# A change to a kernel

A Trainium2 kernel in raw Bass. Each change is traced through the code before it is run; then its result is given, and at the end why.

## The inputs

From the reference program:

~~~python
D_MODEL = 1024
BATCH = 1
SEQ = 256
DEPTH = 2
N_MIXERS = 2
CONV_WIDTH = 3
MLA_HEADS = 8
Q_LORA = 384
KV_LORA = 256
QK_NOPE = 128
QK_ROPE = 64
QK_HEAD = QK_NOPE + QK_ROPE
V_HEAD = 128
ROPE_THETA = 10000.0
ATTN_BLOCK = 128
PEER_HEADS = 8
PEER_KEYS = 128
PEER_EXPERTS = PEER_KEYS * PEER_KEYS
PEER_DKEY = 256
PEER_HALF = PEER_DKEY // 2
PEER_TOPK = 16
PEER_CHUNK = 128
NORM_EPS = 1e-6
kernel_name = "hybrid_shortconv_mla_peer_adaln"
_drawn_inputs = setup_inputs
def setup_inputs(seed: int = 0) -> dict:
    key = jax.random.key(seed)
    ks = jax.random.split(key, 24)
    f32 = jnp.float32
    n_conv = (DEPTH + N_MIXERS - 1) // N_MIXERS
    n_mla = DEPTH // N_MIXERS
    D = D_MODEL
    def nrm(k, shape, std):
        return jax.random.normal(k, shape, f32) * std
    def gain(k, shape):
        return 1.0 + 0.02 * jax.random.normal(k, shape, f32)
    x = jax.random.normal(ks[0], (BATCH, SEQ, D), f32)
    c = jax.random.normal(ks[1], (BATCH, D), f32)
    positions = jnp.broadcast_to(jnp.arange(SEQ, dtype=jnp.int32)[None, :], (BATCH, SEQ))
    return {
        "x": x,
        "c": c,
        "positions": positions,
        "tok_norm": gain(ks[2], (DEPTH, D)),
        "ch_norm": gain(ks[3], (DEPTH, D)),
        "ada_w": nrm(ks[4], (DEPTH, D, 6 * D), 0.5 * D ** -0.5),
        "ada_b": nrm(ks[5], (DEPTH, 6 * D), 0.02),
        "conv_in_w": nrm(ks[6], (n_conv, D, 3 * D), D ** -0.5),
        "conv_w": nrm(ks[7], (n_conv, CONV_WIDTH, D), CONV_WIDTH ** -0.5),
        "conv_out_w": nrm(ks[8], (n_conv, D, D), D ** -0.5),
        "mla_in_w": nrm(ks[9], (n_mla, D, Q_LORA + KV_LORA + QK_ROPE), D ** -0.5),
        "q_a_norm": gain(ks[10], (n_mla, Q_LORA)),
        "kv_a_norm": gain(ks[11], (n_mla, KV_LORA)),
        "q_b_w": nrm(ks[12], (n_mla, Q_LORA, MLA_HEADS * QK_HEAD), Q_LORA ** -0.5),
        "kv_b_w": nrm(ks[13], (n_mla, KV_LORA, MLA_HEADS * (QK_NOPE + V_HEAD)), KV_LORA ** -0.5),
        "q_norm": gain(ks[14], (n_mla, QK_HEAD)),
        "k_norm": gain(ks[15], (n_mla, QK_HEAD)),
        "mla_out_w": nrm(ks[16], (n_mla, MLA_HEADS * V_HEAD, D), (MLA_HEADS * V_HEAD) ** -0.5),
        "peer_q_w": nrm(ks[17], (DEPTH, D, PEER_HEADS * PEER_DKEY), D ** -0.5),
        "peer_subkeys": nrm(ks[18], (DEPTH, PEER_HEADS, 2, PEER_KEYS, PEER_HALF), PEER_HALF ** -0.5),
        "peer_u": nrm(ks[19], (DEPTH, PEER_EXPERTS, D), D ** -0.5),
        "peer_v": nrm(ks[20], (DEPTH, PEER_EXPERTS, D), 0.5),
    }
def setup_inputs(seed=0):
    import zlib
    import numpy as np
    out = dict(_drawn_inputs(seed))
    spreads = {}
    factors = {'tok_norm': 3.017,
     'ch_norm': 19.67,
     'q_a_norm': 8.0,
     'kv_a_norm': 8.0,
     'q_norm': 8.0,
     'k_norm': 8.0}
    for name, (base, spread) in spreads.items():
        noise = np.random.default_rng([zlib.crc32(name.encode()), seed]).standard_normal(out[name].shape)
        drawn = base * np.exp(spread * noise) if base else spread * noise
        out[name] = __import__('jax').numpy.asarray(drawn.astype(out[name].dtype))
    for name, factor in factors.items():
        out[name] = (out[name] * factor).astype(out[name].dtype)
    return out
~~~

## The kernel

This version passes the check below. Parts that the changes do not touch are left out, as marked.

~~~python
from contextlib import ExitStack
import numpy as np
import concourse.bass as bass
from concourse import mybir
F32 = mybir.dt.float32
F32R = mybir.dt.float32r
BF16 = mybir.dt.bfloat16
F16 = mybir.dt.float16
U32 = mybir.dt.uint32
I32 = mybir.dt.int32
ALU = mybir.AluOpType
ACT = mybir.ActivationFunctionType
AX = mybir.AxisListType
P = 128
D = 1024
KB = D // P
T = 256
TT = T // P
# ... lines 19 to 22 left out
KEYS, TOPK = 128, 16
# ... lines 24 to 27 left out
RAW = 4
HI, LO = 4, 2
HI_LEAD = HI - 1
ADA = 6
ADA_FIRST = 40
QUART = KEYS // 4
AHEAD = QUART
GT = 16
DUP = 4
# ... lines 37 to 58 left out
V_TOK, V_CH, V_ADAB, V_CONV, V_QA, V_KVA, V_QN, V_KN = 0, 16, 32, 128, 152, 155, 157, 160
V_N = 164
STAGES = [("conv_in", 24), ("conv_out", 8), ("sel0", 22), ("ahead0", 26), ("mix0", 192), ("last0", 32),
# ... lines 62 to 82 left out
def program(nc, xT_in, c_in, pos_in, vec_in, con_in, ada_in, pan_in, key_in, iota_in, u_in, v_in, out):
    ctx = ExitStack()
    with ctx:
        def sb(name, shape, dt=F32):
            return ctx.enter_context(nc.sbuf_tensor(name, shape, dt))
        def sem(name):
            return ctx.enter_context(nc.semaphore(name))
        xT = sb("xT", [P, KB * T])
        con = sb("con", [P, C_N])
        vec = sb("vec", [P, V_N])
# ... lines 93 to 96 left out
        gain = sb("gain", [P, KB])
        raw = sb("raw", [P, RAW, D])
        w_hi = sb("w_hi", [P, HI, D], F32R)
        w_lo = sb("w_lo", [P, LO, D], F32R)
# ... lines 101 to 104 left out
        arena = sb("arena", [P, 2 * QUART * T])
        ring_g = sb("ring_g", [P, AHEAD * T])
# ... lines 107 to 115 left out
        w32 = sb("w32", [P, 2 * T])
        wt_hi = sb("wt_hi", [P, 2, 2 * T], F32R)
        wt_lo = sb("wt_lo", [P, 2, 2 * T], F32R)
# ... lines 119 to 121 left out
        act32 = ring_g[:, 0:2048]
        s_sb = ring_g[:, 2048:3200].rearrange("p (e n) -> p e n", e=3)
        pT = ring_g[:, 3200:3968].rearrange("p (e n) -> p e n", e=2)
# ... lines 125 to 130 stand in the diff
        ada = arena[:, 10240:10240 + ADA * D].rearrange("p (a d) -> p a d", d=D)
        sq = arena[:, 0:2048]
        c_sb = arena[:, 2048:2048 + T]
# ... lines 134 to 144 left out
        conv_act = [[(w if k < KB // 2 else a)[:, k * T:(k + 1) * T] for k in range(KB)]
                    for w, a in zip(conv_first, (act_hi, act_lo))]
        kv_act = [[w[:, 0, k * T:(k + 1) * T] for k in range(KVB)] for w in (wt_hi, wt_lo)]
        norm_act = [[a[:, k * T:(k + 1) * T] for k in range(KB)] for a in (act_hi, act_lo)]
# ... lines 149 to 182 left out
        PAN = ps[0:2]
        STAT = ps[2]
# ... lines 185 to 187 left out
        YB = ps[2:6]
        GB = ps[6:8]
# ... lines 190 to 196 left out
        conv_sum = ps[7][:, T + 2:T + 14]
# ... lines 198 to 208 left out
        hi_done = sem("panel_hi_ready")
        lo_done = sem("panel_lo_ready")
        pan_done = sem("panel_multiplied")
        pair_lo_used = sem("lo_panel_of_pair_used")
        evac = {n: sem(f"evacuated_{n}") for n, _ in STAGES}
# ... lines 214 to 221 left out
        by_rstd = sem("x_by_rstd_ready")
        gains0 = sem("first_gains_ready")
# ... lines 224 to 233 left out
        norm_hi = sem("normalised_hi_ready")
        norm_ready = sem("normalised_split")
# ... lines 236 to 250 left out
        pan_read = [sem(f"bank_read{l}") for l in range(2)]
        lo_copied = sem("low_products_copied")
        u_summed = sem("products_summed")
# ... lines 254 to 259 stand in the diff
        yt_done = sem("y_transposed")
        yt_added = sem("y_added")
        conv_gated = sem("gated_convolution_ready")
        conv_hi = sem("gated_convolution_hi")
        conv_split = sem("gated_convolution_split")
# ... lines 265 to 292 left out
        o_hi = sem("head_output_hi")
        o_copied = sem("head_output_split")
        block = ctx.enter_context(nc.Block())
        def ring(stage, j, unroll=0, it=0):
            i = BASE[stage] + j
            step = unroll // RAW * 16
            return i % RAW, i % LO, it * step + 16 * (i // RAW + 1), it * unroll + (i + 1)
        @block.sync
        def _(sp):
# ... lines 302 to 308 left out
            def load_ada(n, row, slot):
                sp.wait_ge(ada_used, n + 1)
                sp.dma_start(ada[:, slot, :], ada_in[bass.ds(row, 1)].rearrange("o p n -> p (o n)")
                             ).then_inc(ada_landed[slot], 16)
            def load_experts(l):
                k0 = KEYS * l
# ... lines 315 to 335 left out
            load_ada(0, KB, 0)
            sp.dma_start(xT[:], xT_in).then_inc(s_const, 16)
            sp.dma_start(con[:, 0:C_MASK], con_in[:, 0:C_MASK]).then_inc(s_const, 16)
# ... lines 339 to 347 stand in the diff
            with sp.Fori(0, 2) as it:
                for b in range(4):
                    for j in range(3):
                        load_ada(it * 12 + (16 + 3 * b + j), it * 12 + (16 + 3 * b + j), (16 + 3 * b + j) % ADA)
# ... lines 352 to 371 left out
            for t in range(TT):
                for g in range(2):
                    sp.wait_ge(yt_added, 4 + 2 * t + g + 1)
                    part = lambda a: a.rearrange("p (k t) -> p k t", t=T)[:, 4 * g:4 * g + 4, t * P:(t + 1) * P]
                    sp.dma_start(part(out), part(xT[:])).then_inc(s_out, 16)
            sp.wait_ge(s_out, 64)
        @block.tensor
        def _(pe):
            def product(bank, slots, col0, kb, act0, acts=norm_act):
                for k in range(kb):
                    w = slice(col0 + k * P, col0 + (k + 1) * P)
                    pe.matmul(bank, w_hi[:, slots[0], w], acts[0][act0 + k], start=(k == 0), stop=False)
                    pe.matmul(bank, w_hi[:, slots[0], w], acts[1][act0 + k], start=False, stop=False)
                    last = pe.matmul(bank, w_lo[:, slots[1], w], acts[0][act0 + k], start=False, stop=(k == kb - 1))
                return last
            def wait_panel(stage, j, unroll=0, it=0):
# ... lines 388 to 395 stand in the diff
                            pe.wait_ge(hi, count + k + 1)
                        w = slice(k * P, (k + 1) * P)
                        pe.matmul(PAN[p][:, 0:T], w_hi[:, s[0], w], acts[0][k], start=(k == 0), stop=False)
                        mm = pe.matmul(PAN[p][:, 0:T], w_lo[:, s[1], w], acts[0][k], start=False, stop=False)
                    if k1 == KB:
                        mm.then_inc(pair_lo_used, 1)
            def pair_lo(lo, count, slots, acts):
                for p, s in enumerate(slots):
                    for k in range(KB):
                        if p == 0:
                            pe.wait_ge(lo, count + k + 1)
# ... lines 407 to 416 stand in the diff
            def token_square_sums(n, parts=1):
                for t in range(TT):
# ... lines 419 to 438 left out
            def busy(bank, count):
                for _ in range(count):
                    pe.matmul(bank[:], zero[:], zero[:].unsqueeze(1).broadcast_to([P, 4, P]), start=True, stop=True)
            def wait_split(stage, j, unroll, it):
                slot, lo_slot, _, n = ring(stage, j, unroll, it)
                pe.wait_ge(lo_done, n + RAW)
                return slot, lo_slot
            def wait_u(l, stage, j, unroll, it, nth):
                slots = wait_split(stage, j, unroll, it)
                pe.wait_ge(pan_read[l], nth)
                return slots
            def u_panel(l, stage, j, unroll, it, nth, bank):
                product(bank[:, 0:T], wait_u(l, stage, j, unroll, it, nth), 0, KB, 0).then_inc(pan_done, 1)
            def wide_u_panel(l, stage, j, unroll, it, nth, bank):
                slots = wait_split(stage, j, unroll, it)
                pe.wait_ge(pan_read[l], 2 + AHEAD + 16)
                pe.wait_ge(u_summed, nth)
                for k in range(KB):
                    w, a = slice(k * P, (k + 1) * P), slice(k * T, (k + 1) * T)
                    pe.matmul(bank[:, 0:2 * T], w_hi[:, slots[0], w], act_two[:, :, a], start=(k == 0), stop=False,
                              skip_group_check=True)
# ... lines 460 to 470 stand in the diff
            def v_panel(stage, j, unroll, it, par, e):
                slots = wait_split(stage, j, unroll, it)
                for t in range(TT):
                    mm = v_products(slots, par, e, t)
                mm.then_inc(pan_done, 1)
            def scatter_side(l, par, count):
                pe.wait_ge(hot_ready, count)
                pe.wait_ge(g_read, count + 1)
# ... lines 479 to 485 left out
            def scatter(l, par, count):
                pe.wait_ge(hot_ready, count)
                pe.wait_ge(g_read, count)
# ... lines 489 to 495 left out
            def peer(l):
# ... lines 497 to 502 left out
                def scores(i, h, p):
# ... lines 504 to 506 left out
                        mm = pe.matmul(SC[p][:, t * P:(t + 1) * P], q_sb[:, p, t * P:(t + 1) * P],
                                       keys[:, (2 * h + p) * KEYS:(2 * h + p + 1) * KEYS], start=True, stop=True)
# ... lines 509 to 515 stand in the diff
                        scores(i - 1, *divmod(SEARCH[i - 1][1], 2))
                busy(STAT, 18)
                def turn(t):
# ... lines 519 to 533 left out
                for q in range(3):
                    with pe.Fori(0, 8) as it:
                        for s in range(2):
                            j = 64 * q + 4 * s
                            wide_u_panel(l, f"mix{l}", j, 8, it, it * 4 + (96 * l + 32 * q + 2 * s + 1), PAN[0])
                            pe.wait_ge(wt_ready, it * 2 + (64 * l + 16 * q + s + 1))
# ... lines 540 to 543 left out
                with pe.Fori(0, 7) as it:
                    for s in range(2):
                        pe.wait_ge(wt_ready, it * 2 + (64 * l + 48 + s + 1))
                        v_panel(f"last{l}", 2 * s, 4, it, s, 0)
                        v_panel(f"last{l}", 2 * s + 1, 4, it, s, 1)
                pe.wait_ge(wt_ready, 64 * l + 48 + 14 + 1)
                for e in range(2):
                    v_panel(f"last{l}", e, 4, 7, 0, e)
                def turn_y(t):
                    for g in range(2):
                        pe.wait_ge(y_copied[g], TT * l + t + 1)
                        if t:
                            pe.wait_ge(yt_added, 4 * l + g + 1)
                        for k in range(4):
                            o = t * D + (4 * g + k) * P
                            mm = pe.transpose(GB[g][:, k * P:(k + 1) * P], yrow[:, o:o + P], ident)
                        mm.then_inc(yt_done, 1)
                pe.wait_ge(wt_ready, 64 * l + 48 + 14 + 2)
                slots = []
                for e in range(2):
# ... lines 564 to 575 stand in the diff
                for t in range(TT):
                    for k in range(k0, k0 + blocks):
                        mm = pe.matmul(STAT[:, 2 * n + t:2 * n + t + 1], sqn[:, k * T + t * P:k * T + (t + 1) * P], ones[:, 0:1],
                                       start=(k == k0), stop=(k == k0 + blocks - 1))
# ... lines 580 to 586 left out
            def attention():
                busy(SC[0], 3)
                token_square_sums(3, 2)
                busy(SC[0], 2)
                spread_rstd(3)
# ... lines 592 to 598 stand in the diff
                spread_latent_rstd(1)
                for j in range(4, 7):
                    pe.wait_ge(evac["mla_in"], j - 1)
                    in_panel(j, PAN[j % 2])
                def head_panel(stage, j, bank, width, kb, acts):
                    slots = wait_split(stage, j, 0, 0)
                    product(bank[:, 0:T], slots, 0, kb, 0, acts)
                    product(bank[:, T:2 * T], slots, width, kb, 0, acts).then_inc(pan_done, 1)
                hi_slots, lo_slots = zip(*[ring("v_b", k)[0:2] for k in range(KVB)])
                pe.wait_ge(act_ready, KVB)
                pe.wait_ge(evac["mla_in"], 6)
                for k in range(KVB):
                    pe.wait_ge(lo_done, ring("v_b", k)[3] + RAW)
# ... lines 612 to 619 left out
                    mm.then_inc(pan_done, 1)
# ... lines 621 to 674 left out
                pe.wait_ge(evac["q_b"], 1)
# ... lines 676 to 678 left out
                out_slots = []
                for i in range(HEADS + 3):
                    if i < HEADS:
# ... lines 682 to 686 left out
                        pe.wait_ge(evac["q_b"], h // 2 + 1)
                        pe.wait_ge(qz_ready, h + 1)
                        for t, (c0, c1) in enumerate(((0, P), (P, 3 * P))):
# ... lines 690 to 692 left out
                            for x in range(2):
                                z0 = (2 * h + x) * T + t * P
                                k0 = (2 * x + h // 4) * T
                                mm = pe.matmul(o, qz[:, z0:z0 + P], rot[:, k0:k0 + n], start=False, stop=(x == 1))
                        mm.then_inc(s_done, 1)
# ... lines 698 to 705 stand in the diff
                        h = i - 2
                        pe.wait_ge(p_norm, h + 1)
                        if h >= 2:
# ... lines 709 to 724 left out
                pair_lo(o_copied, 0, out_slots, norm_act)
                for j in range(2, 8):
                    full_panel("mla_out", j)
            pe.sem_inc(pan_done, HI)
# ... lines 729 to 742 stand in the diff
            attention()
            peer(1)
        @block.scalar
        def _(act):
            def split_hi(stage, j, unroll=0, it=0):
                slot, _, count, n = ring(stage, j, unroll, it)
                width = D if unroll else WIDTHS.get(BASE[stage] + j, D)
                act.wait_ge(landed[slot], count)
                act.wait_ge(pan_done, n)
                nc.scalar.copy(w_hi[:, slot, 0:width], raw[:, slot, 0:width]).then_inc(hi_done, 1)
            def split_act(n, c0, width):
                act.wait_ge(f32_ready, n)
                nc.scalar.copy(act_hi[:, c0:c0 + width], lat[:, c0:c0 + width]).then_inc(act_hi_ready, 1)
            def warm(func):
                nc.scalar.activation(warm_to[:], eps[:], func)
            def squares(t, half=None):
                by_block = lambda a, w: a.rearrange("p (k t) -> p k t", t=w)
# ... lines 760 to 805 left out
            def split_weighted(par, count):
                act.wait_ge(w_mul, count)
                nc.scalar.copy(wt_hi[:, par, :], w32[:]).then_inc(wt_hi_ready, 1)
            def peer(l):
# ... lines 810 to 813 left out
                for i, (kind, n) in enumerate(SEARCH):
                    split_hi(f"sel{l}", i + HI_LEAD)
                    if kind == "q":
                        act.wait_ge(pan_done, ring(f"sel{l}", i)[3] + HI)
                        nc.scalar.copy(q_sb[:, n % 2, :], PAN[i % 2][:, 0:T]).then_inc(pan_read[l], 1)
# ... lines 819 to 828 left out
                for j in range(AHEAD - EARLY):
# ... lines 830 to 835 left out
                        nc.scalar.activation(gate, gate, ACT.Exp).then_inc(gate_exp, 1)
                        warm(ACT.Gelu)
# ... lines 838 to 845 stand in the diff
                            copy_low(l, f"mix{l}", j, 8, it, PAN[0], it * 4 + 2 * s)
                            split_hi(f"mix{l}", j + 1 + HI_LEAD, 8, it)
# ... lines 848 to 859 stand in the diff
                            split_hi(f"last{l}", 2 * s + HI_LEAD, 4, it)
                        if not (end and s):
                            split_weighted(1 - s, it * 2 + (64 * l + 48 + s + 2))
                        if not (end and (l or s)):
                            split_hi(f"last{l}", 2 * s + 1 + HI_LEAD, 4, it)
                with act.Fori(0, 7) as it:
# ... lines 866 to 875 stand in the diff
                if l == 0:
                    warm(ACT.Sqrt)
# ... lines 878 to 881 left out
            act.sem_inc(g_read, 2)
# ... lines 883 to 890 left out
            rms_of(1)
            act.wait_ge(rstd_spread, 1)
# ... lines 893 to 901 stand in the diff
            normalise(1, 0, 0)
            split_hi("conv_in", 2)
# ... lines 904 to 909 left out
            act.wait_ge(pan_done, ring("conv_in", 23)[3] + HI)
# ... lines 911 to 916 left out
            def root(sums, col, width, dims, done):
                nc.scalar.activation(rms[:, col:col + width], sums, ACT.Sqrt, bias=eps[:], scale=1.0 / dims).then_inc(done, 1)
# ... lines 919 to 922 left out
            def copy_keys(j):
                act.wait_ge(pan_done, ring("k_b", j)[3] + HI)
                c = slice(j * 2 * T, (j + 1) * 2 * T)
                nc.scalar.copy(kn[:, c], PAN[j % 2][:]).then_inc(evac["k_b"], 1)
# ... lines 927 to 996 left out
            for i in range(HEADS + 3):
# ... lines 998 to 1007 left out
                if i >= 3:
                    h = i - 3
                    act.wait_ge(o_done, h + 1)
                    nc.scalar.copy(act_hi[:, h * T:(h + 1) * T], (OV, STAT)[h % 2][:, 0:T]).then_inc(o_hi, 1)
# ... lines 1012 to 1014 left out
        def _(pool):
            def split_lo(stage, j, unroll=0, it=0):
                slot, lo_slot, _, n = ring(stage, j, unroll, it)
                width = D if unroll else WIDTHS.get(BASE[stage] + j, D)
                pool.wait_ge(hi_done, n)
                if stage in PAIRS_IN_ORDER and LO <= j < 2 * LO:
                    pool.wait_ge(pair_lo_used, LO * PAIRS_IN_ORDER.index(stage) + j - LO + 1)
                else:
                    pool.wait_ge(pan_done, n + HI - LO)
                pool.tensor_tensor(w_lo[:, lo_slot, 0:width], raw[:, slot, 0:width],
                                   w_hi[:, slot, 0:width].bitcast(F32), ALU.subtract).then_inc(lo_done, 1)
            def select_panels(l):
                for j in range(len(SEARCH)):
                    split_lo(f"sel{l}", j)
                for j in range(POOL_AHEAD):
# ... lines 1030 to 1037 stand in the diff
                split_lo("conv_out", j)
            select_panels(0)
            with pool.Fori(0, 96 - ADA_FIRST) as it:
                pool.wait_ge(ada1_used, it + 1)
                pool.sem_inc(ada_seen, 1)
                pool.dma_start(ada1[:], ada_in[bass.ds(it + ADA_FIRST, 1)].rearrange("o p n -> p (o n)")
                               ).then_inc(ada1_landed, 16)
            pool.wait_ge(lo_done, ring("last0", 31)[3] + RAW)
# ... lines 1046 to 1054 left out
        def _(dve):
            def split_lo(stage, j, unroll=0, it=0):
                slot, lo_slot, _, n = ring(stage, j, unroll, it)
                width = D if unroll else WIDTHS.get(BASE[stage] + j, D)
                dve.wait_ge(hi_done, n)
                dve.wait_ge(pan_done, n + HI - LO)
# ... lines 1061 to 1066 left out
            def modulation(col, n, sums=ada_sum):
                dve.drain()
                dve.tensor_tensor(mod[:, bass.ds(col, n)], sums[:, 0:n], vec[:, bass.ds(col + V_ADAB, n)], ALU.add)
                dve.drain()
            def ada_row(row, step, it, j):
                slot = row % ADA
                dve.wait_ge(ada_landed[slot], it * (step // ADA * 16) + 16 * (row // ADA + 1))
                dve.tensor_tensor_reduce(out=ada[:, slot, :], in0=ada[:, slot, :], in1=silu_c, scale=1.0,
                                         scalar=0.0, op0=ALU.mult, op1=ALU.add, accum_out=conv_sum[:, j:j + 1]
                                         ).then_inc(ada_used, 1)
            def ada1_row(n, j):
                dve.wait_ge(ada1_landed, n * 16 + 16)
                dve.tensor_tensor_reduce(out=ada1[:], in0=ada1[:], in1=crow[:], scale=1.0, scalar=0.0, op0=ALU.mult,
                                         op1=ALU.add, accum_out=ada_sum[:, j:j + 1]).then_inc(ada1_used, 1)
            def inverse_rms(n):
                dve.wait_ge(rms_ready, n)
                dve.reciprocal(rstd[:, 0:TT], rms[:, 0:TT]).then_inc(rstd_ready, 1)
            def gains(l, g0, s0):
                sc = mod_col(l, s0 + 1)
                dve.scalar_tensor_tensor(out=gain[:], in0=mod[:, sc:sc + KB], scalar=1.0, in1=vec[:, g0:g0 + KB],
                                         op0=ALU.add, op1=ALU.mult)
                dve.drain()
            def scale_x(n):
                dve.wait_ge(rstd_spread, n)
                for k in range(KB):
                    c = slice(k * T, (k + 1) * T)
                    dve.scalar_tensor_tensor(out=act32[:, c], in0=xT[:, c], scalar=gain[:, k:k + 1], in1=STAT[:, T:2 * T],
                                             op0=ALU.mult, op1=ALU.mult).then_inc(scaled, 1)
            def normalised_lo(n, l, s0):
                sh = mod_col(l, s0)
                for k in range(KB):
                    dve.wait_ge(norm_hi, KB * (n - 1) + k + 1)
                    c = slice(k * T, (k + 1) * T)
# ... lines 1100 to 1111 stand in the diff
                        sqk = sq[:, j * T:(j + 1) * T]
                        if j == 0:
                            dve.tensor_copy(sq_part, sqk)
                        else:
                            i = dve.tensor_tensor(sq_part if j < KB - 2 else sq_sum, sq_part, sqk, ALU.add)
                i.then_inc(sq_summed, 1)
                dve.drain()
                dve.sem_inc(x_ready, 1)
# ... lines 1120 to 1137 left out
            def select(l):
# ... lines 1139 to 1141 left out
                def halves(h):
# ... lines 1143 to 1246 left out
            def first_key_hots(quarter, par, token0):
# ... lines 1248 to 1250 left out
                for x, g in enumerate((gh_t, gl_t)):
                    part = hot_g[:, par, :].rearrange("p (t x a r) -> p t x a r", t=GT, x=2, r=DUP)[:, :, x]
                    i = dve.tensor_tensor(part, wide(hot_a[:, par, :]), each(g, QUART, token0), ALU.mult)
                i.then_inc(hot_ready, 1)
            def add_gates(quarter, nth, token0):
                dve.wait_ge(g_first, nth)
                g = arena[:, quarter % 2 * QUART * T:(quarter % 2 + 1) * QUART * T].rearrange("p (a t) -> p a t", t=T)
                for n in range(2):
                    two = GB[n][:].rearrange("p (t x a) -> p x a t", x=2, a=QUART)
# ... lines 1260 to 1262 left out
            def sum_products(nth, bank, slot):
                dve.wait_ge(lo_copied, nth)
                g = ring_g[:, bass.ds(slot * T, T)]
                dve.tensor_tensor(g, bank[:, 0:T], g, ALU.add).then_inc(u_summed, 1)
            def weigh(slot, key, count, gelus=0):
                dve.drain()
                dve.wait_ge(g_read, count)
                if gelus:
# ... lines 1271 to 1276 stand in the diff
                                  ).then_inc(wt_ready, 1)
            def reduced(out_ap, shift):
                dve.tensor_scalar(angle_b, ang, 1.0 / TWO_PI, shift / TWO_PI, ALU.mult, ALU.add)
# ... lines 1280 to 1291 left out
            def experts(l):
# ... lines 1293 to 1299 left out
                def mix_body(q, it, end):
                    for s in range(2):
                        j = 64 * q + 4 * s
                        token0 = (it * 2 + s) * GT
                        split_lo(f"mix{l}", j + 1, 8, it)
# ... lines 1305 to 1312 stand in the diff
                            weigh(it * 4 + (2 * s + 2), it * 4 + (q % 2 * QUART + 2 * s + 2), 64 * l + 16 * (q + 1) + 2)
                        split_lo(f"mix{l}", j + 4, 8, it)
# ... lines 1315 to 1322 stand in the diff
                    with dve.Fori(0, 7) as it:
                        mix_body(q, it, False)
                    mix_body(q, 7, True)
                if l == 0:
                    gains(1, V_TOK + KB, 0)
                def last_body(it, end):
                    for s in range(2):
                        split_lo(f"last{l}", 2 * s + 1, 4, it)
                        if not (end and s):
                            weigh(it * 4 + (2 * s + 2), it * 4 + (QUART + 2 * s + 2), 64 * l + 64 + 2)
                        if not (end and s):
# ... lines 1334 to 1340 stand in the diff
                    last_body(it, False)
# ... lines 1342 to 1348 stand in the diff
                                      ALU.mult).then_inc(y_copied[1], 1)
                    for g in range(2):
# ... lines 1351 to 1359 left out
                dve.sem_inc(x_ready, 1)
# ... lines 1361 to 1379 left out
            def attention():
                dve.sem_inc(evac["mla_in"], 2)
# ... lines 1382 to 1386 left out
                    dve.tensor_copy(lat[:, k * T:(k + 1) * T], PAN[j % 2][:, 0:T]).then_inc(evac["mla_in"], 1)
# ... lines 1388 to 1418 left out
                dve.sem_inc(lat_in, 1)
# ... lines 1420 to 1431 left out
                    scale_latent(k, q_lat[k])
                for n, k in ((2, 0), (2, 2), (3, 1)):
# ... lines 1434 to 1439 stand in the diff
                    dve.drain()
                    dve.tensor_copy(rk_rope.rearrange("p (h r) -> p h r", r=HALF_ROPE),
                                    rstd[:, 8:24].unsqueeze(2).broadcast_to([P, TT * HEADS, HALF_ROPE])).then_inc(key_rstd, 1)
# ... lines 1443 to 1445 left out
                def copy_queries(p):
                    wait_product("q_b", 2 + p)
                    dve.tensor_copy(qn[:, p * 2 * T:(p + 1) * 2 * T], QN[p][:]).then_inc(evac["q_b"], 1)
                def scale_keys(p):
                    c = slice(p * 2 * T, (p + 1) * 2 * T)
                    dve.wait_ge(bc_done, p + 2)
                    dve.scalar_tensor_tensor(out=kn[:, c], in0=kn[:, c], scalar=gqk, in1=BC[p + 1][:],
                                             op0=ALU.mult, op1=ALU.mult).then_inc(bc_used, 1)
# ... lines 1454 to 1468 left out
                dve.sem_inc(evac["mla_out"], 2)
# ... lines 1470 to 1511 left out
            dve.sem_inc(lo_done, RAW)
            dve.sem_inc(ada_used, ADA)
            dve.sem_inc(ada1_used, 1)
            dve.sem_inc(sc_used, 2)
            dve.sem_inc(evac["conv_in"], 2)
# ... lines 1517 to 1528 stand in the diff
                    ada_row(KB + 4 * half + j, 0, 0, j)
                modulation(4 * half, 4, conv_sum)
                dve.sem_inc(scaled, 4)
            normalised_lo(1, 0, 0)
            def conv_low(k):
                dve.wait_ge(conv_hi, k + 1)
                dve.tensor_tensor(conv_act[1][k], conv_ps[k], conv_act[0][k].bitcast(F32), ALU.subtract
                                  ).then_inc(conv_split, 1)
            for it in range(2):
                for b in range(4):
                    if b:
                        ada_row(15 + 3 * b, 12, it, 3 * b - 1)
                    wait_product("conv_in", 12 * it + 3 * b)
                    dve.tensor_copy(c_sb, PAN[3 * b % 2][:, 0:T]).then_inc(evac["conv_in"], 1)
                    ada_row(16 + 3 * b, 12, it, 3 * b)
                    dve.drain()
                    wait_product("conv_in", 12 * it + 3 * b + 1)
                    dve.tensor_tensor(u_pad[:, 2:2 + T], PAN[(3 * b + 1) % 2][:, 0:T], c_sb, ALU.mult
                                      ).then_inc(evac["conv_in"], 1)
# ... lines 1548 to 1554 left out
                    end = b == 3 and it == 1
# ... lines 1556 to 1560 left out
                    wait_product("conv_in", 12 * it + 3 * b + 2)
                    dve.tensor_tensor(conv_ps[4 * it + b], PAN[(3 * b + 2) % 2][:, 0:T], conv_t, ALU.mult
                                      ).then_inc(evac["conv_in"], 1)
                    dve.drain()
                    dve.sem_inc(conv_gated, 1)
                    if end:
# ... lines 1567 to 1580 stand in the diff
def shape_constants():
    con = np.zeros((P, C_N), np.float32)
    con[:, C_ID:C_ID + P] = np.eye(P)
# ... lines 1584 to 1596 left out
def kernel(x, c, positions, tok_norm, ch_norm, ada_w, ada_b, conv_in_w, conv_w, conv_out_w,
# ... lines 1598 to 1617 left out
    conv_in = np.stack([ci[KB:2 * KB], ci[2 * KB:3 * KB], ci[0:KB]], 1).reshape(3 * KB, P, D)
    lora = Q_LORA + KV_LORA
    rope_in = [np.tile(mla_in_w[0][:, lora + h * HALF_ROPE:lora + (h + 1) * HALF_ROPE], (1, 4)) for h in range(2)]
    mla_in = panels(np.concatenate([mla_in_w[0][:, 0:lora]] + rope_in, 1))
# ... lines 1622 to 1630 left out
    vec = np.concatenate(
        [cols(tok_norm), cols(ch_norm), cols(ada_b), cols(conv_w[0]), cols(q_a_norm), cols(kv_a_norm),
         cols(q_norm[0][0:NOPE])] + ropes(q_norm[0]) + [cols(k_norm[0][0:NOPE])] + ropes(k_norm[0]), 1)
    vec = np.pad(vec, ((0, 0), (0, V_N - vec.shape[1])))
# ... lines 1635 to 1654 left out
~~~

## The check

Each version is built for the chip and then run in the instruction-level simulator with its race detector on. The run must end, and the outputs must be finite and agree with the reference within bounds. A version can fail by a data race, a semaphore race, a deadlock, NaN or inf, wrong values, a read of memory that it has not written, or a refusal by the build. The simulator fills memory that was never written with NaN and refuses most reads of bytes that still belong to an earlier tile.

## Change 1, to the kernel above

~~~diff
--- before.py
+++ after.py
@@ -125,6 +125,8 @@
         rms = ring_g[:, 4096:4608]
         rstd = ring_g[:, 4608:5120]
         q_sb = ring_g[:, 5120:5632].rearrange("p (e n) -> p e n", e=2)
+        two = lambda a: a.rearrange("p (e t) -> p e t", t=T)
+        most, rest = (lambda a: two(a)[:, :, 0:T - GT]), (lambda a: two(a)[:, :, T - GT:T])
         hot32 = [hot_b[:, x, :].bitcast(F32) for x in range(2)]
         cosb, sinb, ang, posi = [hot32[0][:, i * T:(i + 1) * T] for i in range(4)]
         posi = posi.bitcast(I32)
@@ -254,6 +256,8 @@
         u_gelu = sem("summed_gelu_ready")
         w_mul = sem("weighted_gelu_ready")
         wt_hi_ready = sem("weighted_gelu_hi")
+        w_most = sem("weighted_gelu_of_earlier_tokens_ready")
+        wt_hi_most = sem("weighted_gelu_hi_of_earlier_tokens")
         wt_ready = sem("weighted_gelu_split")
         y_done = sem("y_of_tile0_complete")
         y_copied = [sem(f"y_half_rows{g}_ready") for g in range(2)]
@@ -339,9 +343,11 @@
             sp.dma_start(vec[:], vec_in).then_inc(s_const, 16)
             for j in range(1, KB):
                 load_ada(j, KB + j, j % ADA)
+            for j in range(KB // 2):
+                load_ada(KB + j, j, (KB + j) % ADA)
             for j in range(2):
                 load_panel("conv_in", j)
-            for j in range(KB):
+            for j in range(KB // 2, KB):
                 load_ada(KB + j, j, (KB + j) % ADA)
             for j in range(2, RAW):
                 load_panel("conv_in", j)
@@ -388,8 +394,10 @@
                 slots = wait_split(stage, j, unroll, it)
                 pe.wait_ge(evac[stage], it * unroll + (j + 1))
                 return slots
-            def pair_hi(hi, count, slots, acts, k0, k1):
+            def pair_hi(hi, count, slots, acts, k0, k1, wait=None):
                 for p in range(2):
+                    if wait is not None:
+                        slots.append(wait(p))
                     s = slots[p]
                     for k in range(k0, k1):
                         if p == 0:
@@ -407,10 +415,47 @@
                         w = slice(k * P, (k + 1) * P)
                         mm = pe.matmul(PAN[p][:, 0:T], w_hi[:, s[0], w], acts[1][k], start=False, stop=(k == KB - 1))
                     mm.then_inc(pan_done, 1)
-            def first_pair(hi, lo, count, slots, acts=norm_act):
+            def first_pair(hi, lo, count, wait, acts=norm_act, fill=0):
+                slots = []
                 for half in range(2):
-                    pair_hi(hi, count, slots, acts, half * KB // 2, (half + 1) * KB // 2)
+                    if half:
+                        busy(STAT, fill)
+                    pair_hi(hi, count, slots, acts, half * KB // 2, (half + 1) * KB // 2, wait if half == 0 else None)
                 pair_lo(lo, count, slots, acts)
+            def conv_pair():
+                def block(p, k, w, x, start=False, stop=False):
+                    return pe.matmul(PAN[p][:, 0:T], w[:, ring("conv_out", p)[w is w_lo], k * P:(k + 1) * P], conv_act[x][k],
+                                     start=start, stop=stop)
+                first, second = range(KB // 2), range(KB // 2, KB)
+                pe.wait_ge(lo_done, ring("conv_out", 0)[3] + RAW)
+                pe.wait_ge(evac["conv_in"], 2 + 23)
+                for k in first:
+                    pe.wait_ge(conv_split, k + 1)
+                    block(0, k, w_hi, 0, start=(k == 0))
+                    block(0, k, w_lo, 0)
+                    block(0, k, w_hi, 1)
+                pe.wait_ge(hi_done, ring("conv_out", 1)[3])
+                pe.wait_ge(evac["conv_in"], 2 + 24)
+                for k in first:
+                    block(1, k, w_hi, 0, start=(k == 0))
+                    block(1, k, w_hi, 1)
+                for k in second:
+                    pe.wait_ge(conv_hi, k + 1)
+                    block(0, k, w_hi, 0)
+                    mm = block(0, k, w_lo, 0)
+                mm.then_inc(pair_lo_used, 1)
+                pe.wait_ge(lo_done, ring("conv_out", 1)[3] + RAW)
+                for k in second:
+                    block(1, k, w_hi, 0)
+                    block(1, k, w_lo, 0)
+                for k in first:
+                    mm = block(1, k, w_lo, 0)
+                mm.then_inc(pair_lo_used, 1)
+                for p in range(2):
+                    for k in second:
+                        pe.wait_ge(conv_split, k + 1)
+                        mm = block(p, k, w_hi, 1, stop=(k == KB - 1))
+                    mm.then_inc(pan_done, 1)
             def full_panel(stage, j, unroll=0, it=0, acts=norm_act):
                 slots = wait_panel(stage, j, unroll, it)
                 product(PAN[j % 2][:, 0:T], slots, 0, KB, 0, acts).then_inc(pan_done, 1)
@@ -460,11 +505,11 @@
                     mm = pe.matmul(bank[:, 0:T], w_lo[:, slots[1], w], act_hi[:, a], start=False, stop=(k == KB - 1),
                                    skip_group_check=True)
                 mm.then_inc(pan_done, 1)
-            def v_products(slots, par, e, t):
+            def v_products(slots, par, e, t, halves=range(2)):
                 a = slice(e * T + t * P, e * T + (t + 1) * P)
                 for wt, parts in ((wt_hi, (0, 1)), (wt_lo, (0,))):
                     for v in parts:
-                        for n in range(2):
+                        for n in halves:
                             mm = pe.matmul(YB[2 * t + n][:], wt[:, par, a], (w_hi, w_lo)[v][:, slots[v], n * 512:(n + 1) * 512],
                                            start=False, stop=False, skip_group_check=True)
                 return mm
@@ -509,7 +554,7 @@
                     mm.then_inc(sc_done, 1)
                 for i, (kind, n) in enumerate(SEARCH):
                     if i == 0:
-                        first_pair(norm_hi, norm_ready, KB * (2 * l + 1), [wait_u(l, f"sel{l}", p, 0, 0, p + 1) for p in range(2)])
+                        first_pair(norm_hi, norm_ready, KB * (2 * l + 1), lambda p: wait_u(l, f"sel{l}", p, 0, 0, p + 1))
                     if i > 1:
                         u_panel(l, f"sel{l}", i, 0, 0, i + 1, PAN[i % 2])
                     if i and SEARCH[i - 1][0] == "q":
@@ -564,12 +609,14 @@
                     slots.append(wait_split(f"last{l}", 2 + e, 4, 7))
                     mm = v_products(slots[e], 1, e, 0)
                 mm.then_inc(y_done, 1)
-                v_products(slots[0], 1, 0, 1).then_inc(pan_done, 1)
+                for e in range(2):
+                    mm = v_products(slots[e], 1, e, 1, (0,))
+                mm.then_inc(y_done, 1)
                 turn_y(0)
-                mm = v_products(slots[1], 1, 1, 1)
-                mm.then_inc(pan_done, 1)
+                for e in range(2):
+                    v_products(slots[e], 1, e, 1, (1,)).then_inc(pan_done, 1)
                 if l == 0:
-                    busy(YB[0], 4)
+                    busy(YB[0], 2)
                 turn_y(1)
             def latent_sums(n, k0, blocks):
                 pe.wait_ge(lat_sq, n)
@@ -592,7 +639,7 @@
                 busy(SC[0], 4)
                 def in_panel(j, bank):
                     product(bank[:, 0:T], wait_split("mla_in", j, 0, 0), 0, KB, 0).then_inc(pan_done, 1)
-                first_pair(norm_hi, norm_ready, 2 * KB, [wait_panel("mla_in", p) for p in range(2)])
+                first_pair(norm_hi, norm_ready, 2 * KB, lambda p: wait_panel("mla_in", p))
                 in_panel(2, TR[0])
                 latent_sums(1, QB, KVB)
                 in_panel(3, TR[1])
@@ -698,8 +745,7 @@
                     if i == 0:
                         head_sums(2, sqn, query_ropes, 1)
                     if i == HEADS:
-                        out_slots = [wait_panel("mla_out", p) for p in range(2)]
-                        pair_hi(o_hi, 0, out_slots, norm_act, 0, 4)
+                        pair_hi(o_hi, 0, out_slots, norm_act, 0, 4, lambda p: wait_panel("mla_out", p))
                     if i == HEADS + 1:
                         pair_hi(o_hi, 0, out_slots, norm_act, 4, 6)
                     if 2 <= i <= HEADS + 1:
@@ -729,14 +775,15 @@
             pe.sem_inc(g_done, 2)
             pe.wait_ge(s_eps, 1)
             pe.sem_inc(u_summed, 2)
+            busy(PAN[0], 28)
             pe.wait_ge(s_const, 48)
             token_square_sums(1)
             spread_rstd(1)
-            busy(PAN[0], 38)
-            first_pair(norm_hi, norm_ready, 0, [wait_panel("conv_in", p) for p in range(2)])
+            busy(PAN[0], 50)
+            first_pair(norm_hi, norm_ready, 0, lambda p: wait_panel("conv_in", p), fill=5)
             for j in range(2, 24):
                 full_panel("conv_in", j)
-            first_pair(conv_hi, conv_split, 0, [wait_panel("conv_out", p) for p in range(2)], conv_act)
+            conv_pair()
             for j in range(2, 8):
                 full_panel("conv_out", j, acts=conv_act)
             peer(0)
@@ -838,8 +885,10 @@
                     for g in groups_after(j) if j >= SCATTER else ():
                         copy_gates(0, g % 2, 64 * l + g + 1, g * GT)
                 split_weighted(0, 64 * l + 1)
-                for q in range(3):
-                    with act.Fori(0, 8) as it:
+                def split_part(part, ready, count, done):
+                    act.wait_ge(ready, count)
+                    nc.scalar.copy(part(wt_hi[:, 0, :]), part(w32[:])).then_inc(done, 1)
+                def mix_body(q, it, end):
                         for s in range(2):
                             j = 64 * q + 4 * s
                             split_hi(f"mix{l}", j + HI_LEAD, 8, it)
@@ -848,12 +897,21 @@
                             act.wait_ge(u_summed, it * 4 + (96 * l + 32 * q + 2 * s + 3))
                             split_hi(f"mix{l}", j + 2 + HI_LEAD, 8, it)
                             gelu_sum(it * 4 + 2 * s)
+                            if end and s:
+                                split_part(most, w_most, 3 * l + q + 1, wt_hi_most)
                             copy_low(l, f"mix{l}", j + 2, 8, it, PAN[1], it * 4 + (2 * s + 1))
                             copy_first(q + 1, it * 2 + (64 * l + 16 * (q + 1) + s + 1), (it * 2 + s) * GT)
-                            split_weighted(1 - s, it * 2 + (64 * l + 16 * q + s + 2))
+                            if end and s:
+                                split_part(rest, w_mul, it * 2 + (64 * l + 16 * q + s + 2), wt_hi_ready)
+                            else:
+                                split_weighted(1 - s, it * 2 + (64 * l + 16 * q + s + 2))
                             act.wait_ge(u_summed, it * 4 + (96 * l + 32 * q + 2 * s + 4))
                             split_hi(f"mix{l}", j + 3 + HI_LEAD, 8, it)
                             gelu_sum(it * 4 + (2 * s + 1))
+                for q in range(3):
+                    with act.Fori(0, 7) as it:
+                        mix_body(q, it, False)
+                    mix_body(q, 7, True)
                 def last_body(it, end):
                     for s in range(2):
                         if not (end and s and l):
@@ -866,10 +924,7 @@
                     last_body(it, False)
                 last_body(7, True)
                 for t in range(TT):
-                    if t == 0:
-                        act.wait_ge(y_done, l + 1)
-                    else:
-                        act.wait_ge(pan_done, ring(f"last{l}", 31)[3] + HI)
+                    act.wait_ge(y_done, TT * l + t + 1)
                     nc.scalar.mul(yrow[:, 2 * t * 512:(2 * t + 1) * 512], YB[2 * t][:], 1.0 / G_SCALE).then_inc(y_copied[0], 1)
                     if l == 0 and t == 0:
                         split_hi(f"last{l}", 3 + HI_LEAD, 4, 7)
@@ -893,9 +948,9 @@
             nc.scalar.copy(rstd[:, T:2 * T], STAT[:, T:2 * T]).then_inc(rstd0_copied, 1)
             for j in range(2):
                 split_hi("conv_in", j)
-            act.wait_ge(by_rstd, 1)
             act.wait_ge(gains0, 1)
             for k in range(KB):
+                act.wait_ge(by_rstd, 1 + k * 2 // KB)
                 c = slice(k * T, (k + 1) * T)
                 nc.scalar.activation(act32[:, c], act32[:, c], ACT.Copy, scale=gain[:, k:k + 1]).then_inc(by_gain, 1)
             act.wait_ge(by_gain, KB)
@@ -1030,8 +1085,11 @@
                     split_lo(f"ahead{l}", j)
             pool.wait_ge(s_const, 48)
             pool.wait_ge(rstd0_copied, 1)
-            pool.tensor_tensor(act32.rearrange("p (k t) -> p k t", t=T), xT[:].rearrange("p (k t) -> p k t", t=T),
-                               rstd[:, T:2 * T].unsqueeze(1).broadcast_to([P, KB, T]), ALU.mult).then_inc(by_rstd, 1)
+            for half in range(2):
+                c = slice(half * KB * T // 2, (half + 1) * KB * T // 2)
+                by_block = lambda a: a.rearrange("p (k t) -> p k t", t=T)
+                pool.tensor_tensor(by_block(act32[:, c]), by_block(xT[:, c]),
+                                   rstd[:, T:2 * T].unsqueeze(1).broadcast_to([P, KB // 2, T]), ALU.mult).then_inc(by_rstd, 1)
             for j in range(24):
                 split_lo("conv_in", j)
             for j in range(KB):
@@ -1100,12 +1158,14 @@
                     dve.scalar_tensor_tensor(out=act_lo[:, c], in0=act32[:, c], scalar=mod[:, sh + k:sh + k + 1],
                                              in1=act_hi[:, c].bitcast(F32), op0=ALU.add, op1=ALU.subtract
                                              ).then_inc(norm_ready, 1)
-            def add_to_x(stage, l, last_count):
+            def add_to_x(stage, l, last_count, between=None):
                 for j in range(KB):
                     wait_product(stage, j)
                     xk = xT[:, j * T:(j + 1) * T]
                     dve.scalar_tensor_tensor(out=xk, in0=PAN[j % 2][:, 0:T], scalar=mod[:, mod_col(l, 2) + j:mod_col(l, 2) + j + 1],
                                              in1=xk, op0=ALU.mult, op1=ALU.add).then_inc(evac[stage], 1)
+                    if j == 1 and between is not None:
+                        between()
                     if j < KB - 1:
                         dve.drain()
                         dve.wait_ge(sq_block, 8 * l + j + 1)
@@ -1271,6 +1331,13 @@
                     dve.wait_ge(u_gelu, gelus)
                 dve.tensor_tensor(w32[:], ring_g[:, bass.ds(slot * T, 2 * T)], arena[:, bass.ds(key * T, 2 * T)],
                                   ALU.mult).then_inc(w_mul, 1)
+            def weigh_part(part, key, done):
+                dve.drain()
+                dve.tensor_tensor(part(w32[:]), part(ring_g[:, 0:2 * T]), part(arena[:, key * T:(key + 2) * T]), ALU.mult
+                                  ).then_inc(done, 1)
+            def split_part(part, hi_done_of_part, count):
+                dve.wait_ge(hi_done_of_part, count)
+                return dve.tensor_tensor(part(wt_lo[:, 0, :]), part(w32[:]), part(wt_hi[:, 0, :]).bitcast(F32), ALU.subtract)
             def split_weighted(par, count):
                 dve.wait_ge(wt_hi_ready, count)
                 dve.tensor_tensor(wt_lo[:, par, :], w32[:], wt_hi[:, par, :].bitcast(F32), ALU.subtract
@@ -1305,8 +1372,12 @@
                         second_key_hots(s, it * 2 + (64 * l + 16 * (q + 1) + s + 1), token0)
                         split_lo(f"mix{l}", j + 2, 8, it)
                         sum_products(it * 4 + (96 * l + 32 * q + 2 * s + 1), PAN[0], it * 4 + 2 * s)
+                        if end and s:
+                            weigh_part(most, (q + 1) % 2 * QUART, w_most)
                         first_key_hots(q + 1, s, token0)
                         split_lo(f"mix{l}", j + 3, 8, it)
+                        if end and s:
+                            split_part(most, wt_hi_most, 3 * l + q + 1)
                         if l == 0:
                             ada1_row(it * 2 + (16 * q + s), s)
                         if not (end and s):
@@ -1315,8 +1386,10 @@
                         sum_products(it * 4 + (96 * l + 32 * q + 2 * s + 2), PAN[1], it * 4 + (2 * s + 1))
                         add_gates(q + 1, it * 2 + (48 * l + 16 * q + s + 1), token0)
                         if end and s:
-                            weigh(0, (q + 1) % 2 * QUART, 64 * l + 16 * (q + 2) + 2)
-                        split_weighted(1 - s, it * 2 + (64 * l + 16 * q + s + 2))
+                            weigh_part(rest, (q + 1) % 2 * QUART, w_mul)
+                            split_part(rest, wt_hi_ready, it * 2 + (64 * l + 16 * q + s + 2)).then_inc(wt_ready, 1)
+                        else:
+                            split_weighted(1 - s, it * 2 + (64 * l + 16 * q + s + 2))
                     if l == 0:
                         modulation(it * 2 + (ADA_FIRST + 16 * q), 2)
                 for q in range(3):
@@ -1334,7 +1407,7 @@
                             split_lo(f"last{l}", 2 * s + 2, 4, it)
                         if not (end and s):
                             split_weighted(1 - s, it * 2 + (64 * l + 48 + s + 2))
-                        if l == 0 and s == (0 if end else 1):
+                        if l == 0 and s == 1 and not end:
                             ada1_row(it + 48, 0)
                             modulation(it + (ADA_FIRST + 48), 1)
                 with dve.Fori(0, 7) as it:
@@ -1342,7 +1415,7 @@
                 last_body(7, True)
                 for t in range(TT):
                     if t == 0:
-                        dve.wait_ge(y_done, l + 1)
+                        dve.wait_ge(y_done, TT * l + 1)
                     else:
                         wait_product(f"last{l}", 31)
                     dve.tensor_scalar(yrow[:, (2 * t + 1) * 512:(2 * t + 2) * 512], YB[2 * t + 1][:], 1.0 / G_SCALE, None,
@@ -1434,6 +1507,8 @@
                     latent_lo(KVB + n, norm_act[1][k], q_lat[k], norm_act[0][k])
                 dve.scalar_tensor_tensor(out=gqk, in0=vec[:, V_QN:V_QN + 1], scalar=1.0, in1=vec[:, V_KN:V_KN + 1],
                                          op0=ALU.mult, op1=ALU.mult)
+                ada1_row(7 + 48, 0)
+                modulation(7 + (ADA_FIRST + 48), 1)
                 def invert_key_rms():
                     dve.wait_ge(head_rms, 1)
                     dve.reciprocal(rstd[:, 8:24], rms[:, 8:24])
@@ -1517,12 +1592,16 @@
             dve.wait_ge(s_silu, 1)
             for j in range(KB):
                 ada_row(j, 0, 0, j)
-                if j == 5:
+                if j == 3:
                     inverse_rms(1)
             dve.wait_ge(s_const, 48)
-            modulation(KB, KB, conv_sum)
-            gains(0, V_TOK, 0)
-            dve.sem_inc(gains0, 1)
+            scales = conv_sum[:, 0:KB]
+            dve.drain()
+            dve.tensor_tensor(scales, scales, vec[:, V_ADAB + KB:V_ADAB + 2 * KB], ALU.add)
+            dve.drain()
+            dve.scalar_tensor_tensor(out=gain[:], in0=scales, scalar=1.0, in1=vec[:, V_TOK:V_TOK + KB],
+                                     op0=ALU.add, op1=ALU.mult).then_inc(gains0, 1)
+            dve.drain()
             dve.wait_ge(s_silu, 2)
             for half in range(2):
                 for j in range(4):
@@ -1567,14 +1646,16 @@
                         dve.sem_inc(evac["conv_out"], 2)
                         for k in range(KB // 2, KB):
                             conv_low(k)
-                        ada_row(17 + 3 * b, 12, it, 3 * b + 1)
-                        ada_row(15 + 12, 12, it, 11)
-                    if b == 3:
+                    if b == 3 and it == 0:
                         modulation(it * 12 + 16, 12, conv_sum)
                     if it == 0:
                         conv_low(b)
-            gains(0, V_CH, 3)
-            add_to_x("conv_out", 0, 1)
+            def last_rows():
+                ada_row(17 + 9, 12, 1, 10)
+                ada_row(15 + 12, 12, 1, 11)
+                modulation(12 + 16, 12, conv_sum)
+                gains(0, V_CH, 3)
+            add_to_x("conv_out", 0, 1, last_rows)
             peer(0)
             attention()
             peer(1)
~~~

### Trace

1. The hunks, in order.
- Views `two`, `most` (tokens 0..239), `rest` (240..255); new semaphores `w_most`, `wt_hi_most`.
- Sync: ada loads 8..11 precede conv_in panels 0, 1.
- Tensor: `pair_hi` takes a lazy `wait`; `first_pair` gains `fill` on `STAT`; `conv_pair` replaces the conv_out pair; `v_products` takes `halves`; tail order and `y_done` change; `busy` counts move.
- Scalar: `mix_body` with a peeled trip 7, split copies of `w32`, `y_done` counts, `by_rstd` per half.
- Pool: the x·rstd product in two halves.
- Vector: `between` in `add_to_x`, split weighing, `ada1_row(55)` moved to attention, first gains straight from `conv_sum`, rows 38 and 39 moved to `last_rows`.

2. Ada order. Can Sync starve the panels? `load_ada` waits `ada_used >= n + 1`, and `ada_used` starts at 6. Load n=11 needs 12, so six rows consumed. Vector stops after four (`j == 3`) for `rms_ready`. That needs Scalar's `rms_of(1)`, fed by Tensor's `token_square_sums(1)` after `s_const` 48. The vec load precedes the loop, and `rms_of(1)` precedes `split_hi("conv_in", j)`. Nothing printed before it needs a panel, so there is no cycle. The order of n is unchanged, so slot n%6 and the count 16*(n//6+1) still match.

3. First gains. `mod` columns 8..15 are no longer written. Their old reader, `gains(0, V_TOK, 0)`, is replaced by `(scales + 1) * vec[0:8]`, with `vec[40:48]` added first. Each instruction has one PSUM tensor input and one SBUF input, which PSUM's one-input limit for VectorE allows. Drains stand before, between and after, so the next `ada_row` into `conv_sum[:, 0]` follows the read. `gains0` is attached to the producing instruction.

4. x·rstd halves. Scalar waits `1 + k*2//8`: 1 for k=0..3, 2 for k=4..7. Block 4 starts at 1024, exactly the second half. Pool's two instructions touch disjoint columns, and each core takes them in order, so the first increment belongs to the first half.

5. `busy`. The early `busy(PAN[0], 28)` follows `pe.wait_ge(s_eps, 1)`; the writer of `zero` is left out. Does `busy(STAT, 5)` destroy the spread rstd? It follows waits up to `norm_hi` 4. `norm_hi` follows `by_gain`, then `by_rstd`, then Pool's `rstd0_copied`, so the STAT copy is over. Later sums in that bank begin with `start`. With `fill=0` nothing is issued.

6. Lazy waits. `slots.append(wait(p))` runs in half 0 for both p before `pair_lo` uses the list. Mla_out extends `out_slots = []`, and its k ranges 4..6 and later pass no `wait`. Panel 1's low split does not depend on panel 0's matmuls, so waiting later creates no circle.

7. `conv_pair` products. Panel 0: first k get hi·hi, lo·hi, hi·lo; second k get hi·hi, lo·hi, then hi·lo. Panel 1: first k get hi·hi and hi·lo, later lo·hi; second k get all three. That is 24 products each, one `start` at k=0 and `stop` on the last. `evac["conv_in"]` starts at 2: 25 means panel 22 has left PAN[0], 26 means panel 23 has left PAN[1].
`pair_lo_used` rises after panel 0's last `w_lo` read and after panel 1's. Panel 1 uses `w_hi` after `hi_done` n and `w_lo` after `lo_done` n+RAW. `conv_split` 1..4 come from `conv_low(b)` in trip 0, and 5..8 at the end of trip 1. Panel 25's low split needs `pan_done` 28, which is 24 finished conv_in panels plus the initial 4, all issued before. The order closes.

8. `last_rows`. It runs after j=1 of `add_to_x`. The gates read there are mod 16 and 17, written by the it=0 modulation (16..27). Modulation 28..39 reads `conv_sum` 0..11, rows 10 and 11 filled just before, with drains. The last ada load (n=39) needs 34 rows consumed, so Sync is not blocked. The places of `silu_c` and `sq_part` are left out; the ada slots start at arena 10240, away from `sq` at 0..2047.

9. Split weighing at it=7, s=1. Are gates for tokens 0..239 complete? `add_gates` at s=0 wrote 224..239; `weigh_part` drains first. Scalar's `copy_first` of 240..255 is disjoint from `most`. Slots 0 and 1 of `ring_g` got their gelu in trip 0, before Scalar increments Vector has since waited on.
Is `w32` free? At s=0 `split_weighted` waited `wt_hi_ready`, and the drain ends Vector's own read.

10. `wt_hi[:, 0]` is now overwritten earlier. Scalar first does `copy_low(j)` at s=1, whose u panel Tensor issues after the s=0 v panels that read parity 0 (the body lines 540 to 543 are left out, but one `wt_ready` wait precedes them per s). MATMULs complete in program order, as the Trainium skill's page on TensorE states, so the readers are finished. `wt_lo` follows `wt_hi_most`.

11. Counts and waiting. `w_most` reaches 3l+q+1, one per quarter. `w_mul`, `wt_hi_ready` and `wt_ready` still rise once for that pair. Vector's `weigh_part(most)` waits only on `sum_products` of PAN[0], which Scalar has already fed; Scalar then releases `wt_hi_most`. `rest` follows `add_gates`, whose `g_first` comes from the `copy_first` issued before Scalar waits. No circle. The final `wt_ready` covers the `most` subtract because a `weigh_part` drain lies between.
The dropped `g_read` wait guarded Vector's gate writes in mix, as `dve.wait_ge(g_first, nth)` suggests; the drain covers those.

12. Tail. `y_done` is 2l+1 after tile 0 and 2l+2 after YB[2]; Scalar reads YB[2] while Tensor writes YB[3], a different bank. Panel 30's `pan_done` now follows `turn_y(0)`. Scalar's `split_hi(last0, 6, it 7)` needs that panel, but its `y_copied[0]` increment is issued first and Vector's wait for t=0 is only `y_done`. `turn_y(0)` proceeds and the increments follow. Each slot is released after its last half. `busy(YB[0], 2)` follows the copy of YB[0].

13. `ada1_row(55)`. Pool's 56th DMA needs `ada1_used` 56, reached by row 54 in trip 6. Attention waits 896, the value after 56 loads. Mod 95 is first needed in peer(1). `ada_sum` cannot be in PSUM, since PAN, YB and GB fill all eight banks during mix where it is used. The homes of `crow` and `ada1` are left out.

14. No fault follows from the printed lines. The riskiest new access is the early write of `wt_hi[:, 0]`, closed by Scalar's `copy_low(j)` wait on the later u panel. What remains open is buffer placement for `crow`, `silu_c` and `zero`. The forecast is a pass.

Verdict before the run: it passes the check (chance of passing: 80 in 100).

### Result

The version passed the check. It also gave the right result on a Trainium2 chip.

## Why change 1 passed

A near version failed with a data race:

~~~text
PsumBankConflict: PSUM bank conflict (core 0): DVE READ(bank5) and the earlier PE WRITE(bank5) both use PSUM bank 6, partitions 0-31, and nothing orders them: the earlier instruction is PE instruction #6501 and engine DVE is only synchronized with PE instructions through #6489.
Prior Instruction I-5069 :  PE Matmult out=[dt.float32@bank5_set+896:[[1024, 128], [1, 128]]] in=[dt.float32@con_set:[[932, 128], [1, 128]], dt.float32@arena_set+1408:[[16384, 128], [1, 128]]] start_tensor_calc=True stop_tensor_calc=True is_transpose=True tile_size=(128, 128) tile_position=(0, 0)  update:S[y_transposed]++1
[cut]
~~~

From that version to this one:

~~~diff
--- before.py
+++ after.py
@@ -616,7 +616,6 @@
                 for e in range(2):
                     v_products(slots[e], 1, e, 1, (1,)).then_inc(pan_done, 1)
-                turn_y(1)
                 if l == 0:
-                    busy(YB[0], 4)
+                    busy(YB[0], 2)
                 turn_y(1)
             def latent_sums(n, k0, blocks):
~~~

The easiest place to break was the tail of `peer`, where tile 1's transposes reuse the `GB` banks that Vector reads. `turn_y` holds each reuse with `if t: pe.wait_ge(yt_added, 4 * l + g + 1)`: tile 1 may overwrite `GB[g]` only after Vector has added tile 0's result. One call per tile is what that count covers.

The near version calls `turn_y(1)` twice, with `busy(YB[0], 4)` between. The second call waits for the same `y_copied` and `yt_added` values, already met, so it rewrites `GB` while nothing holds it behind Vector's read of the first result.

The message fits: a PE transpose with `update:S[y_transposed]++1` into PSUM bank 6, and Vector ordered only through #6489. Counting matmuls alone, from the last transpose of group 0 in the first call come 4 transposes of group 1, 4 `busy` matmuls and 4 transposes of group 0 again: 12, and 6489 + 12 = 6501. Vector's reading lines are left out, so that pairing is likely.

The rule comes from the message and the Trainium skill's PSUM page: two engines may not use one bank and quadrant unordered. The page names a hardware error for such an overlap; no run of the near version on a chip is shown.

The trace in hindsight. Step 12 is the one at the deciding place. It settled the order of `y_done`, `turn_y(0)` and `pan_done`, and that YB[2] is read while YB[3] is written. It never tested what keeps `turn_y(1)` off `GB`, the `yt_added` wait, so the nearest risk was left unclosed. Steps 5, 8, 10, 11 and 13 rest partly on left-out lines: the writer of `zero`, the place of `silu_c` and `sq_part`, the mix body, what `g_read` guards, the homes of `crow` and `ada1`. Step 11's reading of `g_read` is an inference from `dve.wait_ge(g_first, nth)`, since the lines that raise `g_read` in mix are left out. The pass settles these for the simulator's run, and the right result was also seen on the chip.

To carry over. When matmuls or transposes at a phase's tail are reordered, count how often each PSUM bank is rewritten and check that each rewrite of contents that another engine reads is ordered behind their last reader, as by a wait for a count that is reached only after that read; a repeated call with the same wait value is not held.
